# A change to a kernel

A Trainium2 kernel in Tile. Each change is traced through the code before it is run; then its result is given, and at the end why.

## The reference

~~~python
import jax, jax.numpy as jnp
from jax import lax
import numpy as np
D_MODEL = 1024
BATCH = 1
SEQ = 2048
DEPTH = 1
D_MIX = D_MODEL
HEAD_DIM = 64
D_CONV = D_MIX // 4
CONV_GROUPS = D_CONV // HEAD_DIM
D_SGU = D_MIX // 4
SGU_HEADS = D_SGU // HEAD_DIM
D_SB = D_MIX - D_CONV - D_SGU
SB_HEADS = D_SB // HEAD_DIM
D_IN = 2 * D_CONV + 2 * D_SGU + 3 * D_SB
CONV_K = 31
CHUNK = 128
Q_BLOCK = 128
FFN_CONV_K = 3
D_FF = ((8 * D_MODEL // 3 + 127) // 128) * 128
EPS = 1e-6
kernel_name = "hybrid_conv_sgu_stickbreak_block"
def _rms(x):
    xf = x.astype(jnp.float32)
    return xf * lax.rsqrt(jnp.mean(xf * xf, axis=-1, keepdims=True) + EPS)
def rmsnorm(x, g):
    return (_rms(x) * g.astype(jnp.float32)).astype(x.dtype)
def layernorm(x, g, b):
    xf = x.astype(jnp.float32)
    mu = jnp.mean(xf, axis=-1, keepdims=True)
    var = jnp.mean(jnp.square(xf - mu), axis=-1, keepdims=True)
    y = (xf - mu) * lax.rsqrt(var + EPS)
    return (y * g.astype(jnp.float32) + b.astype(jnp.float32)).astype(x.dtype)
def causal_dwconv(x, w, b):
    c = x.shape[-1]
    k = w.shape[0]
    y = lax.conv_general_dilated(
        x, w[:, None, :].astype(x.dtype), window_strides=(1,), padding=[(k - 1, 0)],
        dimension_numbers=("NWC", "WIO", "NWC"), feature_group_count=c)
    return y + b.astype(x.dtype)
def conformer_conv(a_val, a_gate, conv_w, conv_b, ln_g, ln_b):
    h = a_val * jax.nn.sigmoid(a_gate)
    h = causal_dwconv(h, conv_w, conv_b)
    h = layernorm(h, ln_g, ln_b)
    return jax.nn.silu(h)
def chunked_sgu(u, v, ln_g, ln_b, w_s, b_s):
    bsz, s, c = u.shape
    u = jax.nn.gelu(u, approximate=False)
    v = layernorm(jax.nn.gelu(v, approximate=False), ln_g, ln_b)
    v = v.reshape(bsz, s // CHUNK, CHUNK, SGU_HEADS, HEAD_DIM)
    mask = jnp.tril(jnp.ones((CHUNK, CHUNK), dtype=bool))
    ws = jnp.where(mask[None], w_s, 0.0).astype(v.dtype)
    mixed = jnp.einsum("hts,bnshd->bnthd", ws, v)
    mixed = mixed + b_s.T.astype(v.dtype)[None, None, :, :, None]
    return u * mixed.reshape(bsz, s, c)
def stick_breaking_attention(q, k, v):
    bsz, s, h, d = q.shape
    scale = d ** -0.5
    q = q.transpose(0, 2, 1, 3)
    k = k.transpose(0, 2, 1, 3)
    v = v.transpose(0, 2, 1, 3)
    outs = []
    for i in range(s // Q_BLOCK):
        q0 = i * Q_BLOCK
        n = q0 + Q_BLOCK
        qb = q[:, :, q0:n]
        kb = k[:, :, :n]
        vb = v[:, :, :n]
        z = jnp.einsum("bhqd,bhkd->bhqk", qb, kb).astype(jnp.float32) * scale
        t_pos = q0 + jnp.arange(Q_BLOCK)[:, None]
        s_pos = jnp.arange(n)[None, :]
        mask = s_pos < t_pos
        log_1m_beta = jnp.where(mask, -jax.nn.softplus(z), 0.0)
        log_beta = -jax.nn.softplus(-z)
        log_a = log_beta + lax.cumsum(log_1m_beta, axis=3, reverse=True) - log_1m_beta
        a = jnp.where(mask, jnp.exp(log_a), 0.0)
        outs.append(jnp.einsum("bhqk,bhkd->bhqd", a.astype(vb.dtype), vb))
    o = jnp.concatenate(outs, axis=2).transpose(0, 2, 1, 3)
    return o.reshape(bsz, s, h * d)
def setup_inputs(seed: int = 0) -> dict:
    key = jax.random.key(seed)
    ks = jax.random.split(key, 20)
    f32 = jnp.float32
    def nrm(k, shape, scale):
        return jax.random.normal(k, shape, f32) * scale
    return {
        "x": nrm(ks[0], (BATCH, SEQ, D_MODEL), 1.0),
        "g_mix": 1.0 + nrm(ks[1], (DEPTH, D_MODEL), 0.02),
        "w_in": nrm(ks[2], (DEPTH, D_MODEL, D_IN), D_MODEL ** -0.5),
        "conv_w": nrm(ks[3], (DEPTH, CONV_K, D_CONV), CONV_K ** -0.5),
        "conv_b": nrm(ks[4], (DEPTH, D_CONV), 0.02),
        "conv_ln_g": 1.0 + nrm(ks[5], (DEPTH, D_CONV), 0.02),
        "conv_ln_b": nrm(ks[6], (DEPTH, D_CONV), 0.02),
        "sgu_ln_g": 1.0 + nrm(ks[7], (DEPTH, D_SGU), 0.02),
        "sgu_ln_b": nrm(ks[8], (DEPTH, D_SGU), 0.02),
        "sgu_w": nrm(ks[9], (DEPTH, SGU_HEADS, CHUNK, CHUNK), 0.5 * CHUNK ** -0.5),
        "sgu_b": 1.0 + nrm(ks[10], (DEPTH, SGU_HEADS, CHUNK), 0.02),
        "g_out": 1.0 + nrm(ks[11], (DEPTH, D_MIX), 0.02),
        "w_out": nrm(ks[12], (DEPTH, D_MIX, D_MODEL), D_MIX ** -0.5),
        "g_ffn": 1.0 + nrm(ks[13], (DEPTH, D_MODEL), 0.02),
        "w_up": nrm(ks[14], (DEPTH, D_MODEL, 2 * D_FF), D_MODEL ** -0.5),
        "ffn_conv_w": nrm(ks[15], (DEPTH, FFN_CONV_K, 2 * D_FF), FFN_CONV_K ** -0.5),
        "ffn_conv_b": nrm(ks[16], (DEPTH, 2 * D_FF), 0.02),
        "w_down": nrm(ks[17], (DEPTH, D_FF, D_MODEL), D_FF ** -0.5),
        "g_final": 1.0 + nrm(ks[18], (D_MODEL,), 0.02),
    }
def reference(x, g_mix, w_in, conv_w, conv_b, conv_ln_g, conv_ln_b, sgu_ln_g, sgu_ln_b,
              sgu_w, sgu_b, g_out, w_out, g_ffn, w_up, ffn_conv_w, ffn_conv_b, w_down,
              g_final):
    bsz, s, _ = x.shape
    splits = np.cumsum([D_CONV, D_CONV, D_SGU, D_SGU, D_SB, D_SB]).tolist()
    for l in range(DEPTH):
        h = rmsnorm(x, g_mix[l])
        p = h @ w_in[l]
        a_val, a_gate, b_u, b_v, c_q, c_k, c_v = jnp.split(p, splits, axis=-1)
        y_a = conformer_conv(a_val, a_gate, conv_w[l], conv_b[l], conv_ln_g[l], conv_ln_b[l])
        y_b = chunked_sgu(b_u, b_v, sgu_ln_g[l], sgu_ln_b[l], sgu_w[l], sgu_b[l])
        hs = (bsz, s, SB_HEADS, HEAD_DIM)
        y_c = stick_breaking_attention(c_q.reshape(hs), c_k.reshape(hs), c_v.reshape(hs))
        y = jnp.concatenate([_rms(y_a), _rms(y_b), _rms(y_c)], axis=-1)
        y = (y * g_out[l].astype(jnp.float32)).astype(x.dtype)
        x = x + y @ w_out[l]
        h = rmsnorm(x, g_ffn[l])
        up = causal_dwconv(h @ w_up[l], ffn_conv_w[l], ffn_conv_b[l])
        gate, val = jnp.split(up, 2, axis=-1)
        x = x + (jax.nn.silu(gate) * val) @ w_down[l]
    return rmsnorm(x, g_final)
_first_inputs = setup_inputs
def setup_inputs(seed=0):
    import zlib
    import numpy as np
    out = dict(_first_inputs(seed))
    spreads = {}
    factors = {'g_mix': 2.998,
     'conv_b': 4.015,
     'conv_ln_g': 5.863,
     'conv_ln_b': 7.034,
     'sgu_ln_g': 8.0,
     'sgu_ln_b': 8.0,
     'sgu_b': 8.0,
     'g_out': 3.72,
     'g_ffn': 4.728,
     'ffn_conv_b': 4.954,
     'g_final': 2.903}
    for name, (base, spread) in spreads.items():
        noise = np.random.default_rng([zlib.crc32(name.encode()), seed]).standard_normal(out[name].shape)
        drawn = base * np.exp(spread * noise) if base else spread * noise
        out[name] = __import__('jax').numpy.asarray(drawn.astype(out[name].dtype))
    for name, factor in factors.items():
        out[name] = (out[name] * factor).astype(out[name].dtype)
    return out
_narrow_inputs = setup_inputs
def setup_inputs(seed=0):
    out = dict(_narrow_inputs(seed))
    wider = {'conv_ln_g': 4.39,
     'conv_ln_b': 3.75,
     'sgu_ln_g': 12.0,
     'sgu_ln_b': 12.0,
     'sgu_b': 5.39,
     'g_final': 3.26}
    for name, times in wider.items():
        mean = out[name].mean()
        out[name] = (mean + times * (out[name] - mean)).astype(out[name].dtype)
    return out
_drawn_inputs = setup_inputs
def setup_inputs(seed=0):
    import zlib
    import numpy as np
    out = dict(_drawn_inputs(seed))
    spreads = {}
    factors = {}
    for name, (base, spread) in spreads.items():
        noise = np.random.default_rng([zlib.crc32(name.encode()), seed]).standard_normal(out[name].shape)
        drawn = base * np.exp(spread * noise) if base else spread * noise
        out[name] = __import__('jax').numpy.asarray(drawn.astype(out[name].dtype))
    for name, factor in factors.items():
        out[name] = (out[name] * factor).astype(out[name].dtype)
    return out
~~~

## The kernel

This version passes the check below. Parts that the changes do not touch are left out, as marked.

~~~python
from contextlib import ExitStack
import concourse.bass as bass
import concourse.tile as tile
from concourse import mybir
from concourse.masks import make_identity
from concourse._compat import with_exitstack
F32 = mybir.dt.float32
F32R = mybir.dt.float32r
AF = mybir.ActivationFunctionType
ALU = mybir.AluOpType
PSUM = bass.MemoryType.PSUM
DRAM = bass.MemoryType.DRAM
P = 128
EPS = 1e-6
NEG = -1.0e30
# ... lines 16 to 39 left out
):
    nc = tc.nc
    V, G, A, T = nc.vector, nc.gpsimd, nc.scalar, nc.tensor
    S, D = x.shape[1], x.shape[2]
    KD = D // P
    HALF = S // 2
    NTH = HALF // P
    CONV_K = conv_w.shape[1]
    HALO = CONV_K - 1
    D_FF = w_down.shape[1]
    NF = D_FF // P
    NPAIR = 4
    NKB = S // P
    NQ = S // 512
    KH = KD // 2
    xt = x[0].rearrange("(n p) d -> n p d", p=P)
# ... lines 56 to 58 left out
    w_out_r = w_out[0].rearrange("(k p) c -> k p c", p=P)
    w_down_r = w_down[0].rearrange("(k p) c -> k p c", p=P)
    cpool = ctx.enter_context(tc.tile_pool(name="cpool", bufs=1))
    dpool = ctx.enter_context(tc.tile_pool(name="dpool", bufs=1, space=DRAM))
    qh_d = dpool.tile([NPAIR, P, S], F32R, tag="qh_d", name="qh_d")
    ql_d = dpool.tile([NPAIR, P, S], F32R, tag="ql_d", name="ql_d")
# ... lines 65 to 128 stand in the diff
    convb_c = vec1[:, 24:26]
    convw_c = vec1[:, 26:88]
    sgub_c = vec1[:, 88:92]
    def rstd(dst, ms, tmp):
        V.tensor_scalar(tmp, ms, EPS, None, op0=ALU.add)
        G.tensor_tensor(dst, tmp, mhalf[:, : ms.shape[-1]], op=ALU.pow)
    def mm3(ps, lh, ll, rh, rl, start, stop):
        T.matmul(ps, lh, rh, start=start, stop=False)
        T.matmul(ps, lh, rl, start=False, stop=False)
        T.matmul(ps, ll, rh, start=False, stop=stop)
    def split_pool(hi, lo, src):
        A.copy(hi, src)
        G.tensor_tensor(lo, src, hi, op=ALU.subtract)
    cl, cr = ExitStack(), ExitStack()
    def pool(stack, name, bufs, side="left", space=None):
        kw = {"space": space} if space is not None else {}
        return stack.enter_context(tc.tile_pool(name=name, bufs=bufs, side=side, **kw))
    gp = pool(cl, "gp", 1)
    ep = pool(cl, "ep", 2)
    bp = pool(cl, "bp", 4)
    sp = pool(cl, "sp", 4)
# ... lines 150 to 164 stand in the diff
        wsr = bp.tile([P, 4, P], F32, tag="b4", name="wsr")
        nc.sync.dma_start(wsr, sgu_w[0].rearrange("h t s -> t h s"))
        wsm = bp.tile([P, 4, P], F32, tag="b4", name="wsm")
        for h in range(4):
            G.affine_select(
# ... lines 170 to 176 stand in the diff
        V.tensor_tensor(
            wst_l.rearrange("p h t -> p (h t)"), pt,
            wst_h.rearrange("p h t -> p (h t)"), op=ALU.subtract,
        )
    def load_x(hf, ch):
        hs = []
        for j in range(4):
            xi = xp.tile([P, D], F32, tag="xi", name="xi")
            nc.sync.dma_start(xi, xt[hf * NTH + ch * 4 + j])
            hs.append(xi)
        return hs
    def norm_x(hs):
        for xi in hs:
            junk = bp.tile([P, D], F32, tag="b4", name="junk")
            ms = sp.tile([P, 1], F32, tag="ms", name="ms")
            A.activation(junk, xi, AF.Square, scale=1.0 / 32.0, accum_out=ms)
            tm = sp.tile([P, 1], F32, tag="tm", name="tm")
# ... lines 194 to 197 left out
        hi = hp.tile([P, KD, 512], F32R, tag="hTh", name="hTh")
        lo = hp.tile([P, KD, 512], F32R, tag="hTl", name="hTl")
        for k in range(KD):
            pt = tp.tile([P, 512], F32, tag="tp", name="ptn")
# ... lines 202 to 223 left out
        ps = pj.tile([P, 512], F32, tag="pj", name="pjt")
        cs = slice(ct * P, (ct + 1) * P)
# ... lines 226 to 232 left out
        ps = pj.tile([P, 512], F32, tag="pj", name="pjd")
        ts_ = slice(jj * P, (jj + 1) * P)
# ... lines 235 to 244 left out
            st = sp.tile([P, 6], F32, tag="st", name="st")
            V.bn_stats(st, src[:, j, :])
            V.bn_aggr(mv[:, j, :], st)
        tm = sp.tile([P, 4], F32, tag="tm4", name="tm4")
# ... lines 249 to 261 left out
    def branch_rms(y):
        ms = sp.tile([P, 4], F32, tag="ms4", name="ms4")
        for j in range(4):
            jk = bp.tile([P, 256], F32, tag="jk", name="jk", bufs=1)
            A.activation(
                jk, y[:, j, :], AF.Square, scale=1.0 / 16.0, accum_out=ms[:, j : j + 1]
            )
        tm = sp.tile([P, 4], F32, tag="tm4", name="tm4b")
        rs = sp.tile([P, 4], F32, tag="rs4", name="rs4b")
        rstd(rs, ms, tm)
        for j in range(4):
# ... lines 273 to 279 stand in the diff
                )
            row = row0 + t
            yh = ep.tile([P, 512], F32R, tag="eh", name="yh")
            yl = ep.tile([P, 512], F32R, tag="el", name="yl")
            A.mul(yh, pt, gout_c[:, row : row + 1])
            V.scalar_tensor_tensor(
                yl, pt, gout_c[:, row : row + 1], yh, op0=ALU.mult, op1=ALU.subtract
            )
            dma32(yh_d[row, :, tok0 : tok0 + 512], yh)
            dma32(yl_d[row, :, tok0 : tok0 + 512], yl)
    def conv_steps(cvs):
        for t in range(2):
# ... lines 292 to 298 left out
            for kk in range(1, CONV_K):
                V.scalar_tensor_tensor(
                    cv, glu[:, t, kk : kk + HALF],
                    convw_c[:, 2 * kk + t : 2 * kk + t + 1], cv,
                    op0=ALU.mult, op1=ALU.add,
                )
                yield
    def advance(gen, n):
        for _ in range(n):
            next(gen, None)
# ... lines 309 to 315 stand in the diff
                    T.transpose(
                        pt[:, jj, t * P : (t + 1) * P], cvs[t][:, j * P : (j + 1) * P],
                        ident,
                    )
            A.copy(xc[:, 2 * j2 : 2 * j2 + 2, :], pt)
        ya = bp.tile([P, 4, 256], F32, tag="b4", name="ya")
        layernorm(ya, xc, clng, clnb)
# ... lines 323 to 329 stand in the diff
        vh = bp.tile([P, 4, 4, 64], F32R, tag="b4", name="vh")
        vl = bp.tile([P, 4, 4, 64], F32R, tag="b4", name="vl")
        vnv = vn.rearrange("p n (h d) -> p h n d", h=4)
        split_pool(vh, vl, vnv)
        return vh, vl
    def branch_b_tail(uv, vh, vl, hf, q4):
        pm = mp.tile([P, 4, 4, 64], F32, tag="mp", name="pm")
        for h in range(4):
            mm3(pm[:, h], wst_h[:, h, :], wst_l[:, h, :], vh[:, h], vl[:, h], True, True)
        yb = bp.tile([P, 4, 256], F32, tag="b4", name="yb")
        for h in range(4):
            hs_ = slice(h * 64, (h + 1) * 64)
            V.scalar_tensor_tensor(
                yb[:, :, hs_], pm[:, h], sgub_c[:, h : h + 1], uv[:, :, hs_],
# ... lines 344 to 358 stand in the diff
                pg = proj_t(w, 2 + t, hT[ch])
                sg = ep.tile([P, 512], F32, tag="sg", name="sg", bufs=1)
                A.activation(sg, pg, AF.Sigmoid)
                pv = proj_t(w, t, hT[ch])
                V.tensor_tensor(
# ... lines 364 to 371 stand in the diff
        uvs = []
        for q4 in range(2):
            uv = bp.tile([P, 4, 512], F32, tag="uv", name="uv", bufs=2)
            for j in range(4):
# ... lines 376 to 381 stand in the diff
            for ct in range(NPAIR):
                for ch in range(2):
                    ps = proj_t(w, ct, hT[ch])
                    eh = ep.tile([P, 512], F32R, tag="eh", name="eh")
                    el = ep.tile([P, 512], F32R, tag="el", name="el")
                    A.copy(eh, ps)
                    V.tensor_tensor(el, ps, eh, op=ALU.subtract)
# ... lines 389 to 400 stand in the diff
            if hf == 0 and j == 2:
                xs = load_x(1, 0)
                norm_x(xs)
            if hf == 0 and j == 4:
                nxt.append(transpose_x(xs))
                xs = load_x(1, 1)
                norm_x(xs)
            ps = proj_d(w, hT[j // 4], j % 4)
            vt = ep.tile([P, NPAIR, 4, 64], F32R, tag="vt", name="vt", bufs=2)
            psv = ps.rearrange("p (a b d) -> p a b d", a=NPAIR, b=2)
            A.copy(vt[:, :, 0:4:3, :], psv)
            for b in range(2):
                V.tensor_tensor(
                    vt[:, :, 1 + b, :], psv[:, :, b, :], vt[:, :, 3 * b, :],
# ... lines 415 to 426 stand in the diff
    ap_ = pool(cr, "ap", 1, "right")
    tp2 = pool(cr, "tp2", 3, "right")
    zp = pool(cr, "zp", 2, "right", space=PSUM)
    atp = pool(cr, "atp", 2, "right", space=PSUM)
# ... lines 431 to 437 stand in the diff
    otp = pool(cl, "otp", 2, space=PSUM)
    gffn_b = wo.tile([P, D], F32, tag="gffn_b", name="gffn_b")
    wo_h, wo_l = [], []
    def load_wo(f):
        raw = xo.tile([P, D], F32, tag="xo", name="rawo")
        nc.sync.dma_start(raw, w_out_r[f])
# ... lines 444 to 448 left out
    def store_blocks(n, he, ho):
        dst = hc_d[n // NTH, :, (n % NTH) // 2]
        b11, b21 = he[:, 0:512], he[:, 512:1024]
        b12, b22 = ho[:, 0:512], ho[:, 512:1024]
        nc.sync.dma_start(dst[0], b11)
        nc.sync.dma_start(dst[1], b21)
        nc.sync.dma_start(dst[2], b22)
        t3 = xo.tile([P, 512], F32, tag="t3", name="t3", bufs=1)
        G.tensor_tensor(t3, b22, b12, op=ALU.subtract)
        G.tensor_tensor(b12, b12, b11, op=ALU.subtract)
        G.tensor_tensor(b22, b22, b12, op=ALU.subtract)
        G.tensor_tensor(b21, b21, b22, op=ALU.subtract)
        nc.sync.dma_start(dst[3], b22)
# ... lines 462 to 519 stand in the diff
        qB = kv.tile([P, 512], F32R, tag="qB", name="qB")
        dma32(qA[0:64], qh_d[pr, 0:64, t_s])
        dma32(qA[64:128], ql_d[pr, 0:64, t_s])
        dma32(qB[0:64], ql_d[pr, 64:128, t_s])
        dma32(qB[64:128], qh_d[pr, 64:128, t_s])
        return qA, qB
# ... lines 526 to 550 left out
    def front(p, kc, hd, j):
        if kc not in p.kv:
            p.kv[kc] = load_kv(kc, p.pr)
        kt, kL = p.kv[kc][hd], p.kv[kc][2]
        qt = p.q[hd]
        diag = kc == p.qs
        hr = slice(64 * hd, 64 * hd + 64)
# ... lines 558 to 564 stand in the diff
        om = ap_.tile([P, 513], F32, tag="om", name="om", bufs=10)
        be = ap_.tile([P, 512], F32, tag="be", name="be", bufs=10)
        A.activation(om[:, :w_], pz[:, :w_], AF.Sigmoid, scale=-0.125)
        A.activation(be[:, :w_], pz[:, :w_], AF.Sigmoid, scale=0.125)
        if diag:
            V.memset(om[:, w_ : w_ + 1], 1.0)
# ... lines 571 to 581 left out
    def transpose_a(p, kc, hd, b, a4):
        j0 = b if kc == p.qs else 0
        c_ = slice(j0 * P, 512)
        pt = atp.tile([P, 512], F32, tag="atp", name="pat")
# ... lines 586 to 594 left out
    def times_v(p, kc, hd, b, ah, al, c_):
# ... lines 596 to 599 left out
        first = kc == p.qs and b == 0
        T.matmul(po[:, c_], vb, ah[:, c_], start=first, stop=False)
        T.matmul(po[:, c_], vb, al[:, c_], start=False, stop=kc == 0 and b == 3)
    def finish_pair(p, sq):
        pr = p.pr
        yp = tp2.tile([P, 512], F32, tag="tmp", name="yp", bufs=2)
        tmp = tp2.tile([P, 512], F32, tag="tmp", name="tmp", bufs=2)
        for hd in range(2):
            hr = slice(64 * hd, 64 * hd + 64)
            other = slice(64 * (1 - hd), 64 * (1 - hd) + 64)
            A.copy(tmp[hr], p.po[hd][other])
            V.tensor_tensor(yp[hr], p.po[hd][hr], tmp[hr], op=ALU.add)
        ych = yc.tile([P, 512], F32R, tag="ych", name="ych")
        ycl = yc.tile([P, 512], F32R, tag="ycl", name="ycl")
# ... lines 614 to 625 stand in the diff
            T.matmul(
                pq[:, j : j + 1], sq[:, j * P : (j + 1) * P], ones, start=True, stop=True
            )
        rc = yb_.tile([P, 4], F32, tag="rc", name="rc")
        rct = yb_.tile([P, 4], F32, tag="rct", name="rct")
        V.tensor_scalar(rct, pq[:, :4], 1.0 / 512.0, EPS, op0=ALU.mult, op1=ALU.add)
        G.tensor_tensor(rc, rct, mhalf[:, :4], op=ALU.pow)
        return rc
    units = [
        (qs, pr, kc, hd)
        for qs in range(NQ)
        for pr in range(NPAIR)
        for kc in range(qs, -1, -1)
# ... lines 639 to 650 stand in the diff
            qs, pr, kc, hd = units[u]
            if (qs, pr) not in pairs:
                pairs[qs, pr] = Pair(qs, pr)
            a4s.setdefault(u, []).append(front(pairs[qs, pr], kc, hd, j))
            if s_ == 0:
# ... lines 656 to 661 stand in the diff
            parts_t[u, b] = transpose_a(pairs[qs, pr], kc, hd, b, a4s[u])
        if 0 <= s_ - LAG_V < 4 * NU:
            u, b = divmod(s_ - LAG_V, 4)
            qs, pr, kc, hd = units[u]
            p = pairs[qs, pr]
            times_v(p, kc, hd, b, *parts_t.pop((u, b)))
# ... lines 668 to 686 stand in the diff
    r3 = pool(cr, "r3", 2, "right")
    sm = pool(cr, "sm", 6, "right")
    s3 = pool(cr, "s3", 2, "right")
    halo = s3.tile([P, 2 * NF, 2], F32, tag="halo", name="halo", bufs=1)
    def small(dt=F32, nm="sm"):
        return sm.tile([P, 512], dt, tag="sm", name=nm)
    def raw_tile(i):
        return r3.tile([P, D], F32, tag=f"raw{i}", name=f"raw{i}")
    def v4(t):
        return t.rearrange("p (k c) -> p k c", k=4)
    def w_parts(src, nm):
        hi = wu.tile([P, KH, P], F32R, tag="wuh", name=f"wh{nm}")
        lo = wu.tile([P, KH, P], F32R, tag="wul", name=f"wl{nm}")
        split_pool(hi, lo, src)
        return hi, lo
    def up_weights(f):
        raw = []
        for s_ in range(2):
            r_ = raw_tile(s_).rearrange("p (k c) -> p k c", k=KD)
            c0 = s_ * D_FF + f * P
# ... lines 707 to 711 left out
        V.tensor_tensor(s1, a21, a22, op=ALU.add)
        V.tensor_tensor(s2, s1, a11, op=ALU.subtract)
        yield w_parts(a11, "11")
        yield w_parts(a12, "12")
        V.tensor_tensor(a12, a12, s2, op=ALU.subtract)
        yield w_parts(a12, "4")
        yield w_parts(s2, "2")
        V.tensor_tensor(a11, a11, a21, op=ALU.subtract)
# ... lines 720 to 725 stand in the diff
    cl.close()
    cl = ExitStack()
    th = pool(cl, "th", 56)
    wk = pool(cl, "wk", 8)
    ups = pool(cl, "ups", 8, space=PSUM)
    def bank(nm):
# ... lines 732 to 744 stand in the diff
                for j in range(4):
                    T.transpose(
                        pt[:, j * P : (j + 1) * P], st[j][:, k * P : (k + 1) * P], ident
                    )
                hi, lo = t_tile("thh"), t_tile("thl")
                A.copy(hi, pt)
                V.tensor_tensor(lo, pt, hi, op=ALU.subtract)
                parts.append((hi, lo))
            yield parts
    def add(dst, ps, other):
        V.tensor_tensor(dst, ps, other, op=ALU.add)
# ... lines 756 to 758 left out
    def up_quad(hf, f, parts, blocks, hook):
        us = []
        for s_ in range(2):
            u = wk.tile([P, 2 + HALF], F32, tag="wk", name=f"u{s_}")
# ... lines 763 to 791 left out
        for s_ in range(2):
# ... lines 793 to 795 left out
            t_ = wk.tile([P, 2 + HALF], F32, tag="wk", name=f"t{s_}")[:, :HALF]
# ... lines 797 to 806 left out
        V.tensor_tensor(gv[1], gv[0], gv[1], op=ALU.mult)
        return gv[1]
    PRODUCTS = [
        (0, "11", ((0, 0), (0, 1), (1, 0), (1, 1))),
        (1, "21", ((0, 0),)),
        (6, "22", ((0, 1),)),
        (5, "3", ((1, 0), (1, 1))),
        (3, "1", ((0, 1), (1, 1))),
# ... lines 815 to 856 stand in the diff
            if t_ is not None:
                dst.append(t_)
    def act_parts(hf, sb, m):
# ... lines 860 to 866 stand in the diff
                    "f p t -> p f t"
                ),
            )
            hi = wu.tile([P, KH, P], F32R, tag="wuh", name="sah")[:, :n, :]
            lo = wu.tile([P, KH, P], F32R, tag="wul", name="sal")[:, :n, :]
            A.copy(hi, ar)
# ... lines 873 to 879 stand in the diff
            if i >= len(hblk):
                take(hgen, hblk, i + 1 - len(hblk))
            return hblk[i]
        d_gen, d_w = down_weights(PRODUCTS[0][1]), []
        order = [r_ * NFH + f for f in range(NFH) for r_ in range(2)]
        e = None
        for qi, f in enumerate(order):
            nxt = []
# ... lines 888 to 899 left out
            f0 = f - NFH
# ... lines 901 to 903 left out
            d_ = wk.tile([P, 2 + HALF], F32, tag="wk", name="d_")
# ... lines 905 to 917 left out
            a_ = wk.tile([P, 2 + HALF], F32, tag="wk", name="acc")[:, :D]
# ... lines 919 to 957 left out
                ms = s3.tile([P, 2], F32, tag="ms", name="msf")
# ... lines 959 to 963 left out
                tm = s3.tile([P, 1], F32, tag="tm", name="tmf")
# ... lines 965 to 981 left out
def kernel(**inputs):
# ... lines 983 to 989 left out
    for name in _INS:
        a = _np.ascontiguousarray(inputs[name])
        arrays[f"in_{name}_dram"] = a
        args.append(
            nc.dram_tensor(
                f"in_{name}_dram", a.shape, _mybir.dt.from_np(a.dtype), kind="ExternalInput"
            ).ap()
        )
# ... lines 998 to 1004 stand in the diff
    return got[0]
~~~

## The check

Each version is built for the chip and then run in the instruction-level simulator with its race detector on. The run must end, and the outputs must be finite and agree with the reference within bounds. A version can fail by a data race, a semaphore race, a deadlock, NaN or inf, wrong values, a read of memory that it has not written, or a refusal by the build. The simulator fills memory that was never written with NaN and refuses most reads of bytes that still belong to an earlier tile. Tile gives a tile its slot at its first write; tiles of one tag take their slots in the order in which the code first writes them, while other ready work may be reordered; a deadlock over slots is found when the kernel is built. The race detector takes semaphore waits and drains, with what follows from them, as order. Queue order serves between TensorE's matmuls and transposes, except in the row-tile case below; on another engine it does not order a compute instruction's write after an earlier compute instruction's read, whatever the distance. It also counts as data races, when nothing orders them, two engines on one PSUM bank and 32-partition quadrant, reads included; two matmuls from different row tiles of one tiling mode into one bank and quadrant; and two Pool instructions in which different Q7 cores both read or both write the same 16 partitions, the cores being counted from each operand's start partition. A wait on an engine's compute instruction covers its earlier compute instructions. Most reads of SBUF or PSUM bytes last written under another tensor's name are refused, padding included.

## Change 1, to the kernel above

~~~diff
--- before.py
+++ after.py
@@ -65,64 +65,22 @@
     kh_d = dpool.tile([NPAIR, P, S], F32R, tag="kh_d", name="kh_d")
     kl_d = dpool.tile([NPAIR, P, S], F32R, tag="kl_d", name="kl_d")
     v_d = dpool.tile([NKB, P, NPAIR * 256], F32R, tag="v_d", name="v_d")
-    yh_d = dpool.tile([4, P, S], F32R, tag="yh_d", name="yh_d")
-    yl_d = dpool.tile([4, P, S], F32R, tag="yl_d", name="yl_d")
+    yh_d = dpool.tile([8, P, S], F32R, tag="yh_d", name="yh_d")
+    yl_d = dpool.tile([8, P, S], F32R, tag="yl_d", name="yl_d")
     x1_d = dpool.tile([NKB, P, D], F32, tag="x1_d", name="x1_d")
     NFH = NF // 2
     s_d = dpool.tile([2, 7, NFH, P, 512], F32, tag="s_d", name="s_d")
+    wd_d = dpool.tile([4, P, NFH, 512], F32, tag="wd_d", name="wd_d")
     hc_d = dpool.tile([2, 7, 4, P, 512], F32, tag="hc_d", name="hc_d")
     def dma32(dst, src):
         nc.sync.dma_start(dst.bitcast(F32), src.bitcast(F32))
     ident = cpool.tile([P, P], F32, tag="ident", name="ident")
-    make_identity(nc, ident)
     ident_r = cpool.tile([P, P], F32R, tag="ident_r", name="ident_r")
-    V.tensor_copy(ident_r, ident)
     mask_r = cpool.tile([P, P], F32R, tag="mask_r", name="mask_r")
     mhalf = cpool.tile([P, 16], F32, tag="mhalf", name="mhalf")
-    V.memset(mhalf, -0.5)
     ones = cpool.tile([P, 1], F32, tag="ones", name="ones")
-    V.memset(ones, 1.0)
     vec1 = cpool.tile([P, 92], F32, tag="vec1", name="vec1")
     vec2 = cpool.tile([P, 176], F32, tag="vec2", name="vec2")
-    rffn = cpool.tile([P, NKB], F32, tag="rffn", name="rffn")
-    with tc.tile_pool(name="ini", bufs=1) as ini, tc.tile_pool(
-        name="inips", bufs=2, space=PSUM
-    ) as inips:
-        mf = ini.tile([P, P], F32, tag="mf", name="mf")
-        V.memset(mf, NEG)
-        m2 = ini.tile([P, P], F32, tag="m2", name="m2")
-        G.affine_select(
-            out=m2, in_=mf, pattern=[[1, P]], compare_op=ALU.is_ge,
-            fill=0.0, base=0, channel_multiplier=-1,
-        )
-        V.tensor_copy(mask_r, m2)
-        r1 = ini.tile([92, P], F32, tag="r1", name="r1")
-        for row, src in (
-            (0, g_mix), (8, g_ffn), (16, g_out), (24, conv_b),
-        ):
-            n = src.shape[1] // P
-            nc.sync.dma_start(r1[row : row + n], src[0].rearrange("(k p) -> k p", p=P))
-        nc.sync.dma_start(r1[26:88], conv_w[0].rearrange("k (t p) -> (k t) p", p=P))
-        nc.sync.dma_start(r1[88:92], sgu_b[0])
-        pt = inips.tile([P, 512], F32, tag="ip", name="pt1")
-        T.transpose(pt[:, :92], r1, ident[:92, :92])
-        V.tensor_copy(vec1, pt[:, :92])
-        for h in range(2):
-            r2 = ini.tile([88, P], F32, tag="r2", name=f"r2_{h}")
-            if h == 0:
-                nc.sync.dma_start(
-                    r2, ffn_conv_w[0, 0:2].rearrange("j (c p) -> (j c) p", p=P)
-                )
-            else:
-                nc.sync.dma_start(
-                    r2[:44], ffn_conv_w[0, 2].rearrange("(c p) -> c p", p=P)
-                )
-                nc.sync.dma_start(
-                    r2[44:88], ffn_conv_b[0].rearrange("(c p) -> c p", p=P)
-                )
-            pt = inips.tile([P, 512], F32, tag="ip", name=f"pt2_{h}")
-            T.transpose(pt[:, :88], r2, ident[:88, :88])
-            V.tensor_copy(vec2[:, 88 * h : 88 * h + 88], pt[:, :88])
     gmix_c = vec1[:, 0:8]
     gffn_c = vec1[:, 8:16]
     gout_c = vec1[:, 16:24]
@@ -150,15 +108,55 @@
     xp = pool(cl, "xp", 4)
     tp = pool(cl, "tp", 2, space=PSUM)
     mp = pool(cl, "mp", 1, space=PSUM)
+    bt = pool(cr, "bt", 1, "right", space=PSUM)
     hp = pool(cr, "hp", 2, "right")
     wp = pool(cr, "wp", 5, "right")
     rp = pool(cr, "rp", 2, "right")
-    pj = pool(cr, "pj", 4, "right", space=PSUM)
+    pj = pool(cr, "pj", 3, "right", space=PSUM)
     wst_h = gp.tile([P, 4, P], F32R, tag="wst_h", name="wst_h")
     wst_l = gp.tile([P, 4, P], F32R, tag="wst_l", name="wst_l")
     glu = gp.tile([P, 2, HALO + HALF], F32, tag="glu", name="glu")
     lnc = [gp.tile([P, 256], F32, tag=f"ln{n}", name=f"ln{n}") for n in range(4)]
     clng, clnb, slng, slnb = lnc
+    def constants():
+        make_identity(nc, ident)
+        V.tensor_copy(ident_r, ident)
+        V.memset(mhalf, -0.5)
+        V.memset(ones, 1.0)
+        mf = bp.tile([P, P], F32, tag="b4", name="mf")
+        V.memset(mf, NEG)
+        m2 = bp.tile([P, P], F32, tag="b4", name="m2")
+        G.affine_select(
+            out=m2, in_=mf, pattern=[[1, P]], compare_op=ALU.is_ge,
+            fill=0.0, base=0, channel_multiplier=-1,
+        )
+        V.tensor_copy(mask_r, m2)
+        r1 = bp.tile([92, P], F32, tag="b4", name="r1")
+        for row, src in ((0, g_mix), (8, g_ffn), (16, g_out), (24, conv_b)):
+            n = src.shape[1] // P
+            nc.sync.dma_start(r1[row : row + n], src[0].rearrange("(k p) -> k p", p=P))
+        nc.sync.dma_start(r1[26:88], conv_w[0].rearrange("k (t p) -> (k t) p", p=P))
+        nc.sync.dma_start(r1[88:92], sgu_b[0])
+        pt = bt.tile([P, 512], F32, tag="bt", name="pt1")
+        T.transpose(pt[:, :92], r1, ident[:92, :92])
+        V.tensor_copy(vec1, pt[:, :92])
+    def ffn_constants():
+        for h in range(2):
+            r_ = bp.tile([88, P], F32, tag="b4", name="r_")
+            if h == 0:
+                nc.sync.dma_start(
+                    r_, ffn_conv_w[0, 0:2].rearrange("j (c p) -> (j c) p", p=P)
+                )
+            else:
+                nc.sync.dma_start(
+                    r_[:44], ffn_conv_w[0, 2].rearrange("(c p) -> c p", p=P)
+                )
+                nc.sync.dma_start(
+                    r_[44:88], ffn_conv_b[0].rearrange("(c p) -> c p", p=P)
+                )
+            pt = bt.tile([P, 512], F32, tag="bt", name="pt2")
+            T.transpose(pt[:, :88], r_, ident[:88, :88])
+            V.tensor_copy(vec2[:, 88 * h : 88 * h + 88], pt[:, :88])
     def branch_constants():
         for t_, src in zip(lnc, (conv_ln_g, conv_ln_b, sgu_ln_g, sgu_ln_b)):
             nc.sync.dma_start(t_, src[0].partition_broadcast(P))
@@ -170,7 +168,7 @@
                 out=wsm[:, h, :], in_=wsr[:, h, :], pattern=[[-1, P]],
                 compare_op=ALU.is_ge, fill=0.0, base=0, channel_multiplier=1,
             )
-        pt = tp.tile([P, 512], F32, tag="tp", name="ptw")
+        pt = bt.tile([P, 512], F32, tag="bt", name="ptw")
         for h in range(4):
             T.transpose(pt[:, h * P : (h + 1) * P], wsm[:, h, :], ident)
         A.copy(wst_h.rearrange("p h t -> p (h t)"), pt)
@@ -273,7 +271,7 @@
             V.tensor_scalar(y[:, j, :], y[:, j, :], rs[:, j : j + 1], None, op0=ALU.mult)
     def store_t(src, row0, tok0):
         for t in range(2):
-            pt = tp.tile([P, 512], F32, tag="tp", name="pst")
+            pt = bt.tile([P, 512], F32, tag="bt", name="pst")
             for j in range(4):
                 T.transpose(
                     pt[:, j * P : (j + 1) * P], src[:, j, t * P : (t + 1) * P], ident
@@ -309,7 +307,7 @@
     def branch_a_tail(cvs, hf, q4):
         xc = bp.tile([P, 4, 256], F32, tag="b4", name="xc")
         for j2 in range(2):
-            pt = tp.tile([P, 2, 256], F32, tag="tp", name="pta")
+            pt = bt.tile([P, 2, 256], F32, tag="bt", name="pta")
             for jj in range(2):
                 j = q4 * 4 + j2 * 2 + jj
                 for t in range(2):
@@ -323,7 +321,7 @@
         A.activation(xc, ya, AF.Sigmoid)
         G.tensor_tensor(ya, ya, xc, op=ALU.mult)
         branch_rms(ya)
-        store_t(ya, 0, hf * HALF + q4 * 512)
+        return lambda: store_t(ya, 0, hf * HALF + q4 * 512)
     def branch_b_norm(uv):
         vn = uv[:, :, 256:512]
         layernorm(vn, vn, slng, slnb)
@@ -344,15 +342,43 @@
                 op0=ALU.add, op1=ALU.mult,
             )
         branch_rms(yb)
-        store_t(yb, 2, hf * HALF + q4 * 512)
+        return lambda: store_t(yb, 2, hf * HALF + q4 * 512)
+    def down_blocks():
+        for f in range(NFH):
+            r0 = xp.tile([P, D], F32, tag="xi", name="wd0")
+            r1 = xp.tile([P, D], F32, tag="xi", name="wd1")
+            nc.sync.dma_start(r0, w_down_r[f])
+            nc.sync.dma_start(r1, w_down_r[NFH + f])
+            b11, b12, b21, b22 = r0[:, 0:512], r0[:, 512:D], r1[:, 0:512], r1[:, 512:D]
+            t3 = xp.tile([P, D], F32, tag="xi", name="wd3")[:, 0:512]
+            G.tensor_tensor(t3, b22, b12, op=ALU.subtract)
+            G.tensor_tensor(b12, b12, b11, op=ALU.subtract)
+            G.tensor_tensor(b22, b22, b12, op=ALU.subtract)
+            G.tensor_tensor(b21, b21, b22, op=ALU.subtract)
+            for i, t_ in enumerate((b12, b22, t3, b21)):
+                nc.sync.dma_start(wd_d[i, :, f, :], t_)
+            yield
+    xs = load_x(0, 0)
+    constants()
     V.memset(glu[:, :, 0:HALO], 0.0)
-    xs = load_x(0, 0)
     norm_x(xs)
     hT = [transpose_x(xs)]
     w = load_w(0)
     xs = load_x(0, 1)
     norm_x(xs)
     hT.append(transpose_x(xs))
+    wd_gen = down_blocks()
+    later = []
+    def after(n, fn):
+        later.append([n, fn])
+    def tick():
+        for e in list(later):
+            e[0] -= 1
+            if e[0] <= 0:
+                later.remove(e)
+                e[1]()
+    def put_off_store(fn, n):
+        after(n, fn)
     for hf in range(2):
         for ch in range(2):
             for t in range(2):
@@ -364,8 +390,10 @@
                     glu[:, t, HALO + ch * 512 : HALO + (ch + 1) * 512], pv, sg,
                     op=ALU.mult,
                 )
+                tick()
         if hf == 0:
             branch_constants()
+            ffn_constants()
         cvs = []
         conv = conv_steps(cvs)
         w = load_w(512)
@@ -376,6 +404,7 @@
                 ps = proj_d(w, hT[q4], j)
                 A.activation(uv[:, j, :], ps, AF.Gelu)
                 advance(conv, 2)
+                tick()
             uvs.append((uv, *branch_b_norm(uv)))
         for c0, hd, ld in ((1536, kh_d, kl_d), (1024, qh_d, ql_d)):
             w = load_w(c0)
@@ -389,12 +418,12 @@
                     t0 = hf * HALF + ch * 512
                     dma32(hd[ct, :, t0 : t0 + 512], eh)
                     dma32(ld[ct, :, t0 : t0 + 512], el)
-                    advance(conv, 3)
+                    advance(conv, 2 if c0 == 1536 else 3)
+                    if hf == 0 and ch == 1:
+                        advance(wd_gen, 2 if ct < 2 else 1)
+                    tick()
                     if c0 == 1536 and ct in (0, 2) and ch == 1:
-                        branch_b_tail(*uvs[ct // 2], hf, ct // 2)
-        advance(conv, 62)
-        if hf == 0:
-            V.tensor_copy(glu[:, :, 0:HALO], glu[:, :, HALF : HALF + HALO])
+                        after(3, branch_b_tail(*uvs[ct // 2], hf, ct // 2))
         w = load_w(2048)
         nxt = []
         for j in range(NTH):
@@ -415,12 +444,20 @@
                     op=ALU.subtract,
                 )
             dma32(v_d[hf * NTH + j], vt.rearrange("p a b d -> p (a b d)"))
-            if j in (2, 5):
-                branch_a_tail(cvs, hf, j // 4)
+            advance(conv, 2)
+            tick()
+            if j == 3:
+                advance(conv, 62)
+                if hf == 0:
+                    V.tensor_copy(glu[:, :, 0:HALO], glu[:, :, HALF : HALF + HALO])
+            if j in (3, 6):
+                after(3, branch_a_tail(cvs, hf, j // 4))
         if hf == 0:
             w = load_w(0)
             nxt.append(transpose_x(xs))
             hT = nxt
+    while later:
+        tick()
     cr.close()
     cr = ExitStack()
     kv = pool(cr, "kv", 2, "right")
@@ -431,7 +468,7 @@
     cl.close()
     cl = ExitStack()
     wo = pool(cl, "wo", 1)
-    yc = pool(cl, "yc", 6)
+    yc = pool(cl, "yc", 2)
     yb_ = pool(cl, "yb_", 2)
     xo = pool(cl, "xo", 2)
     opp = pool(cl, "opp", 2, space=PSUM)
@@ -462,58 +499,58 @@
         nc.sync.dma_start(dst[4], t3)
         nc.sync.dma_start(dst[5], b12)
         nc.sync.dma_start(dst[6], b21)
-    def out_proj(qs, ycs, rc):
+    def out_loads(n):
+        ts_ = slice(n * P, (n + 1) * P)
+        x1 = xo.tile([P, D], F32, tag="xo", name="x1")
+        nc.sync.dma_start(x1, xt[n])
+        t = []
+        for src, tag in ((yh_d, "yh"), (yl_d, "yl")):
+            y = yb_.tile([P, 8, P], F32R, tag=tag, name=tag)
+            for f in (0, 4):
+                dma32(y[:, f : f + 4], src[f : f + 4, :, ts_].rearrange("f p t -> p f t"))
+            t.append(y)
+        return x1, *t
+    def out_proj(qs, rc):
         even = None
+        nxt = out_loads(qs * 4)
         for j in range(4):
             n = qs * 4 + j
-            x1 = xo.tile([P, D], F32, tag="xo", name="x1")
-            nc.sync.dma_start(x1, xt[n])
-            yh = yb_.tile([P, 4, P], F32R, tag="yabh", name="yabh")
-            yl = yb_.tile([P, 4, P], F32R, tag="yabl", name="yabl")
-            ts_ = slice(n * P, (n + 1) * P)
-            dma32(yh, yh_d[:, :, ts_].rearrange("f p t -> p f t"))
-            dma32(yl, yl_d[:, :, ts_].rearrange("f p t -> p f t"))
-            js = slice(j * P, (j + 1) * P)
+            x1, yh, yl = nxt
             for nh in range(2):
                 cs = slice(nh * 512, (nh + 1) * 512)
-                ps = opp.tile([P, 512], F32, tag="opp", name="pab")
-                for f in range(4):
-                    mm3(
-                        ps, yh[:, f, :], yl[:, f, :], wo_h[f][:, cs], wo_l[f][:, cs],
-                        f == 0, f == 3,
-                    )
-                    if f < 3:
-                        yield
-                V.tensor_tensor(x1[:, cs], ps, x1[:, cs], op=ALU.add)
-                yield
-                ps = opp.tile([P, 512], F32, tag="opp", name="pc")
-                for f in range(4):
-                    mm3(
-                        ps, ycs[f][0][:, js], ycs[f][1][:, js],
-                        wo_h[4 + f][:, cs], wo_l[4 + f][:, cs], f == 0, f == 3,
-                    )
-                    if f < 3:
-                        yield
-                V.scalar_tensor_tensor(
-                    x1[:, cs], ps, rc[:, j : j + 1], x1[:, cs],
-                    op0=ALU.mult, op1=ALU.add,
-                )
-                if nh == 1:
-                    nc.sync.dma_start(x1_d[n], x1)
-                    h = xo.tile([P, D], F32, tag="h", name="h")
-                    ms = yb_.tile([P, 1], F32, tag="ms", name="ms2")
-                    A.activation(h, x1, AF.Square, scale=1.0 / 32.0, accum_out=ms)
-                    tm = yb_.tile([P, 1], F32, tag="tm", name="tm2")
-                    r = yb_.tile([P, 1], F32, tag="r", name="r_ffn")
-                    rstd(r, ms, tm)
-                    V.scalar_tensor_tensor(
-                        h, x1, r, gffn_b, op0=ALU.mult, op1=ALU.mult
-                    )
-                    if j % 2 == 0:
-                        even = h
+                if nh == 1 and j < 3:
+                    nxt = out_loads(n + 1)
+                for g in range(2):
+                    ps = opp.tile([P, 512], F32, tag="opp", name="pab")
+                    for f in range(4 * g, 4 * g + 4):
+                        mm3(
+                            ps, yh[:, f, :], yl[:, f, :], wo_h[f][:, cs], wo_l[f][:, cs],
+                            f % 4 == 0, f % 4 == 3,
+                        )
+                        if f % 4 < 3:
+                            yield
+                    if g == 0:
+                        V.tensor_tensor(x1[:, cs], ps, x1[:, cs], op=ALU.add)
                     else:
-                        store_blocks(n, even, h)
-                yield
+                        V.scalar_tensor_tensor(
+                            x1[:, cs], ps, rc[:, j : j + 1], x1[:, cs],
+                            op0=ALU.mult, op1=ALU.add,
+                        )
+                    if nh == 1 and g == 1:
+                        nc.sync.dma_start(x1_d[n], x1)
+                        h = xo.tile([P, D], F32, tag="h", name="h")
+                        ms = yb_.tile([P, 1], F32, tag="ms", name="ms2")
+                        A.activation(h, x1, AF.Square, scale=1.0 / 32.0, accum_out=ms)
+                        tm = yb_.tile([P, 1], F32, tag="tm", name="tm2")
+                        r = yb_.tile([P, 1], F32, tag="r", name="r_ffn")
+                        rstd(r, ms, tm)
+                        G.tensor_scalar(h, x1, r, 1.0, op0=ALU.mult, op1=ALU.mult)
+                        G.tensor_tensor(h, h, gffn_b, op=ALU.mult)
+                        if j % 2 == 0:
+                            even = h
+                        else:
+                            store_blocks(n, even, h)
+                    yield
     def load_q(qs, pr):
         t_s = slice(qs * 512, (qs + 1) * 512)
         qA = kv.tile([P, 512], F32R, tag="qA", name="qA")
@@ -558,7 +595,9 @@
         w_ = P * (j + 1) if diag else 512
         j_s = slice(j * P, (j + 1) * P)
         pz = zp.tile([P, 512], F32, tag="zp", name="pz")
-        T.matmul(pz[:, :w_], qt[:, j_s], kt[:, :w_], start=True, stop=False)
+        anchor[0] = T.matmul(
+            pz[:, :w_], qt[:, j_s], kt[:, :w_], start=True, stop=False
+        )
         T.matmul(pz[:, :w_], qt[hr, j_s], kL[hr, :w_], start=False, stop=not diag)
         if diag:
             T.matmul(pz[:, w_ - P : w_], ident_r, mask_r, start=False, stop=True)
@@ -614,12 +653,14 @@
         gc = gout_c[:, 4 + pr : 5 + pr]
         A.mul(ych, yp, gc)
         V.scalar_tensor_tensor(ycl, yp, gc, ych, op0=ALU.mult, op1=ALU.subtract)
+        t_s = slice(p.qs * 512, (p.qs + 1) * 512)
+        dma32(yh_d[4 + pr, :, t_s], ych)
+        dma32(yl_d[4 + pr, :, t_s], ycl)
         if pr == 0:
             A.square(sq, yp)
         else:
             A.square(tmp, yp)
             V.tensor_tensor(sq, sq, tmp, op=ALU.add)
-        return ych, ycl
     def rms_c(sq):
         pq = opp.tile([P, 512], F32, tag="opp", name="pq")
         for j in range(4):
@@ -639,12 +680,14 @@
         for hd in range(2)
     ]
     pairs = {}
-    ycs, sqs = {}, {}
+    anchor = [None]
+    sqs = {}
     filler = iter(())
     debt = 0.0
     LAG_T, LAG_V = 7, 9
     NU = len(units)
     a4s, parts_t = {}, {}
+    start_fill = None
     for s_ in range(4 * NU + LAG_V):
         if s_ < 4 * NU:
             u, j = divmod(s_, 4)
@@ -656,6 +699,16 @@
                 nc.sync.dma_start(gffn_b, g_ffn[0].partition_broadcast(P))
             if s_ < 24 and s_ % 3 == 0:
                 load_wo(s_ // 3)
+        if s_ == start_fill:
+            q_done = max(sqs)
+            filler = out_proj(q_done, rms_c(sqs[q_done]))
+        qs = units[min(s_ // 4, NU - 1)][0]
+        if s_ < 4 * NU:
+            debt += 1.08 * 64.0 / (32 * (qs + 1))
+        while debt >= 1.0:
+            with tc.issue_after(anchor[0].ins):
+                next(filler, None)
+            debt -= 1.0
         if 0 <= s_ - LAG_T < 4 * NU:
             u, b = divmod(s_ - LAG_T, 4)
             qs, pr, kc, hd = units[u]
@@ -668,19 +721,13 @@
             if kc == 0 and hd == 1 and b == 3:
                 if pr == 0:
                     sqs[qs] = yb_.tile([P, 512], F32, tag="sq", name="sq", bufs=1)
-                    ycs[qs] = []
-                ycs[qs].append(finish_pair(p, sqs[qs]))
+                finish_pair(p, sqs[qs])
                 if pr == NPAIR - 1:
                     for _ in filler:
                         pass
-                    filler = out_proj(qs, ycs[qs], rms_c(sqs[qs]))
-        qs = units[min(s_ // 4, NU - 1)][0]
-        if s_ < 4 * NU:
-            debt += 1.4 * 64.0 / (32 * (qs + 1))
-        while debt >= 1.0:
-            next(filler, None)
-            debt -= 1.0
-    last = filler
+                    filler = iter(())
+                    start_fill = s_ + 3
+    last = out_proj(NQ - 1, rms_c(sqs[NQ - 1]))
     cr.close()
     cr = ExitStack()
     wu = pool(cr, "wu", 8, "right")
@@ -720,6 +767,20 @@
         yield w_parts(a11, "3")
         yield w_parts(s1, "1")
         yield w_parts(a22, "22")
+    def stage_h(hf, b, narrow):
+        if narrow:
+            st = [small(nm="hst") for _ in range(4)]
+            for j in range(4):
+                nc.sync.dma_start(st[j], hc_d[hf, b, j])
+            return st
+        st = []
+        for j in (0, 2):
+            t_ = wk.tile([P, 2 + HALF], F32, tag="wk", name="hst2")[:, :HALF]
+            t_ = t_.rearrange("p (j c) -> p j c", j=2)
+            nc.sync.dma_start(t_, hc_d[hf, b, j : j + 2].rearrange("j p c -> p j c"))
+            st += [t_[:, 0, :], t_[:, 1, :]]
+        return st
+    first_block = stage_h(0, 0, True)
     up_parts = list(up_weights(0))
     for _ in last:
         pass
@@ -732,13 +793,12 @@
         return ups.tile([P, 512], F32, tag="ups", name=nm)
     def t_tile(nm):
         return th.tile([P, 512], F32R, tag="t", name=nm)
-    def h_blocks(hf):
+    def h_blocks(hf, first=None):
+        staged = [first] if first else []
         for b in range(7):
-            st = []
-            for j in range(4):
-                t_ = small(nm="hst")
-                nc.sync.dma_start(t_, hc_d[hf, b, j])
-                st.append(t_)
+            while len(staged) < min(7, b + (3 if hf == 0 else 1)):
+                staged.append(stage_h(hf, len(staged), hf == 1))
+            st = staged[b]
             parts = []
             for k in range(KH):
                 pt = bank("pth")
@@ -815,42 +875,23 @@
         (4, "2", ((0, 1), (1, 0), (1, 1))),
         (2, "4", ((1, 0),)),
     ]
+    DIRECT = {"11": (0, 0), "21": (NFH, 0), "22": (NFH, 512)}
+    COMBINED = {"1": 0, "2": 1, "3": 2, "4": 3}
     def down_weights(tb):
-        for f in range(NFH):
-            lo_, hi_ = slice(0, 512), slice(512, 1024)
-            need = {
-                "11": (lo_, None), "21": (None, lo_), "22": (None, hi_),
-                "3": (hi_, hi_), "1": (slice(0, 1024), None),
-                "2": (slice(0, 1024), hi_), "4": (slice(0, 1024), slice(0, 1024)),
-            }[tb]
-            t = []
-            for r_ in range(2):
-                if need[r_] is None:
-                    t.append(None)
-                    continue
-                t_ = raw_tile(r_)
-                nc.sync.dma_start(t_[:, need[r_]], w_down_r[r_ * NFH + f, :, need[r_]])
-                t.append(t_)
-            def sub(dst, a, b):
-                V.tensor_tensor(dst, a, b, op=ALU.subtract)
-                return dst
-            if tb == "11":
-                src = t[0][:, lo_]
-            elif tb == "21":
-                src = t[1][:, lo_]
-            elif tb == "22":
-                src = t[1][:, hi_]
-            elif tb == "3":
-                src = sub(t[1][:, hi_], t[1][:, hi_], t[0][:, hi_])
+        for f0 in range(0, NFH, 2):
+            n = min(2, NFH - f0)
+            t_ = raw_tile(f0 // 2 % 2).rearrange("p (f c) -> p f c", f=2)[:, :n, :]
+            if tb in DIRECT:
+                r_, c0 = DIRECT[tb]
+                src = w_down_r[r_ + f0 : r_ + f0 + n, :, c0 : c0 + 512]
+                src = src.rearrange("f p c -> p f c")
             else:
-                src = sub(t[0][:, hi_], t[0][:, hi_], t[0][:, lo_])
-                if tb != "1":
-                    src = sub(t[1][:, hi_], t[1][:, hi_], src)
-                if tb == "4":
-                    src = sub(t[1][:, lo_], t[1][:, lo_], src)
-            hi, lo = t_tile("dwh"), t_tile("dwl")
-            split_pool(hi, lo, src)
-            yield hi, lo
+                src = wd_d[COMBINED[tb], :, f0 : f0 + n, :]
+            nc.sync.dma_start(t_, src)
+            for i in range(n):
+                hi, lo = t_tile("dwh"), t_tile("dwl")
+                split_pool(hi, lo, t_[:, i, :])
+                yield hi, lo
     def take(gen, dst, n):
         for _ in range(n):
             t_ = next(gen, None)
@@ -860,7 +901,7 @@
         parts = []
         for f0 in (0, 4, 8):
             n = min(4, NFH - f0)
-            ar = v4(small(nm="ar"))[:, :n, :]
+            ar = v4(th.tile([P, 512], F32, tag="t", name="ar"))[:, :n, :]
             nc.sync.dma_start(
                 ar,
                 s_d[hf, sb, f0 : f0 + n, :, m * P : (m + 1) * P].rearrange(
@@ -873,7 +914,7 @@
             V.tensor_tensor(lo, ar, hi, op=ALU.subtract)
             parts += [(hi[:, i, :], lo[:, i, :]) for i in range(n)]
         return parts
-    hgen = h_blocks(0)
+    hgen = h_blocks(0, first_block)
     hblk = []
     for hf in range(2):
         def blocks(i):
@@ -998,7 +1039,7 @@
     for i, (shape, dtype) in enumerate(_OUTS):
         dt = _mybir.dt.from_np(_np.dtype(dtype))
         args.append(nc.dram_tensor(f"out_{i}_dram", shape, dt, kind="ExternalOutput").ap())
-    with _tile.TileContext(nc) as tc:
+    with _tile.TileContext(nc, schedule_with_timeline_sim=True) as tc:
         kernel_body(tc, *args)
     r = _run(nc, [arrays], core_ids=[0])
     got = tuple(r.results[0][f"out_{i}_dram"] for i in range(len(_OUTS)))
~~~

### Trace

1. The diff, in order.
 - `yh_d`/`yl_d` grow to 8 rows. `wd_d` [4,P,11,512] is new DRAM. `rffn` and the `ini`/`inips` setup block go.
 - PSUM pool `bt` (1) is added and `pj` goes from 4 to 3. `constants()` and `ffn_constants()` use tags `b4` and `bt`.
 - `ptw`, `pst` and `pta` move from `tp` to `bt`.
 - The branch tails return lambdas, run later by `after`/`tick`.
 - `down_blocks` uses tag `xi` and writes `wd_d`.
 - Conv pacing changes; the halo copy and the branch A calls move to j = 3 and 6.
 - `yc` goes from 6 to 2. `out_loads` and a new `out_proj` arrive, with `G` operations on `h`. `anchor`, `issue_after` and `start_fill` are added.
 - `finish_pair` writes rows 4..7 of `yh_d`/`yl_d`.
 - `stage_h` uses tags `sm`/`wk`. `down_weights` reads `wd_d`. `ar` moves to tag `t`. The scheduler gets a flag.

2. PSUM banks. In phase 1, `tp` takes 2, `mp` holds 4*4*64*4 = 4096 bytes = 2 banks, `bt` 1 and `pj` 3, making 8. The attention phase keeps `zp` 2, `atp` 2, `opp` 2, `otp` 2, also 8. The `bt` tiles are used strictly one after another, each read out before the next in the code.

3. Constants. Are `vec1`, `ident` or `mhalf` read before they are written? `constants()` stands before `norm_x(xs)`, the first user of `mhalf` through `rstd`. `gmix_c` is only a view taken earlier. `r1` gets rows 0..25 from four loads, 26..87 and 88..91, so all 92 rows read by the transpose are written. `r_` gets 88 rows in both trips (88, or 44+44). `vec2` is filled during hf = 0, before phase 3. `rffn` has no printed reader; the left-out lines cannot be checked.

4. Deferred stores and the four `b4` slots. After the q4 loop, vh0, vl0, vh1 and vl1 hold all four. The first `branch_b_tail` writes `yb` only after `pm` is complete, so vh0/vl0 are releasable. It is registered at ct 0, ch 1 after that trip's `tick()`. The ticks at (1,0), (1,1), (2,0) fire it, before the second tail at (2,1). The second fires at c0 = 1024, (0,0). Neither wait contains a printed `b4` tile that needs more than the free slots.

5. Branch A: the call at j = 3 stores at the tick of j = 6, ahead of the second call in the same trip. During this, `norm_x` at j = 4 uses `junk`, with three slots left. The j = 6 store fires at j = 7 and then two glu ticks of hf = 1; in hf = 1 `while later: tick()` empties the list before `cr.close()`. `bt` is therefore still open.

6. Conv. The steps before the V loop number 2*8 + 2*8 + 3*8 = 56. Four trips ask for 8 more, and `advance(conv, 62)` at j = 3 exhausts the generator whatever the hidden setup yields. `cvs[0]` and `cvs[1]` are complete before `branch_a_tail(cvs, hf, j // 4)`, with j//4 = 0 then 1. The halo copy follows every conv read in program order, and the next glu writes come later.

7. `down_blocks`. NF = 22, NFH = 11. The advances are 2+2+1+1 for each c0, twice, giving 12: eleven trips and one exhausted `next`. Each trip takes three `xi` of four, released after its own stores; the earlier `xs` are already transposed. Algebra: b12' = b12-b11 (old "1"), b22' = b22-b12' (old "2"), t3 = original b22-b12 (old "3"), b21' = b21-b22' (old "4"). `COMBINED` maps 0,1,2,3 to exactly that enumeration. No swap.

8. The attention output. `finish_pair` writes `yh_d[4 + pr]` and `store_t` rows 0..3, so all eight rows exist for the 512 tokens before `out_proj(qs)` reads them, and Tile orders the DRAM tile accesses. The `g` loop uses f 0..3 unscaled, then 4..7 scaled by `rc`; start at f%4 == 0 and stop at 3 agree with the old two groups.

9. Could `q_done = max(sqs)` name the wrong block? The finish is at step s, `start_fill` = s+3. The next pair (1,0) ends 16 steps later, so `sqs` has not gained a key and its single `sq` slot is still the right one. For the last block, `start_fill` lies past the loop, and `last = out_proj(NQ - 1, ...)` takes it. `out_proj` has 4*2*2*4 = 64 yields; anything unused is drained by `for _ in filler`.

10. Slots there: two `x1` are live from nh = 1 on, with `xo` at 2 slots; the third is requested one j later, after the first has been consumed. `yh`/`yl` go the same way. `even` and `h` fill both `h` slots until `store_blocks`. Space: `yc` drops 24 KiB to 8, `yb_` gains 8 KiB, so the phase shrinks.

11. `issue_after(anchor[0].ins)`: `front` runs at s_ = 0, so the anchor exists. The edge goes from later filler matmuls to an earlier traced matmul, always forward in code order, so with the data dependencies alone it closes no cycle.

12. `G.tensor_scalar(h, x1, r, 1.0, ...)` and `G.tensor_tensor(h, h, gffn_b)` have SBUF operands only, all starting at partition 0, so each Q7 core stays on its own 16 partitions. The Trainium skill (GPSIMD Engine Reference) says program order does not bind cores across partitions, but none is crossed here.

13. `stage_h` wide: a [P,2,512] view of 1024 columns matches `hc_d[hf, b, j:j+2]`. With block b+2 staged ahead, at most three blocks = 6 `wk` tiles, plus two `u` tiles = 8 slots. This just fits; the `t` tiles of `up_quad` stand after. `first_block` uses 4 of 6 `sm`, in a pool that stays open.

14. `down_weights`: pairs f0 = 0,2..10, the last with n = 1, and reads only `[:, :n]`, so no unwritten half is used. `DIRECT` offsets (0,0), (11,0), (11,512) match b11, b21, b22.

15. `ar` in tag `t` (56 slots): is there a slot deadlock? Seven h blocks fill 7*8 = 56. In the down phase two weight sets need 44, leaving 12 for `ar`. The danger is h blocks of hf = 1 queued in the tag ahead of an `ar` whose reader must free the current weights. The lines deciding when these are taken are left out, so this stays open.

16. Weighing: no printed line shows a fault. The riskiest new access is the phase-two read of `yh_d` rows 4..7, closed by `dma32(yh_d[4 + pr, :, t_s], ych)` standing before `out_proj` in tracked DRAM. The residual risk is a build-time slot cycle in tag `t` or under the new scheduling flag. The forecast is that the version will pass.

Verdict before the run: it passes the check (chance of passing: 75 in 100).

### Result

The version passed the check.

## Why change 1 passed

A near version produced NaN or inf:

~~~text
NonfiniteError: hc_d_70 has 65536 nan elements, 100%
~~~

From that version to this one:

~~~diff
--- before.py
+++ after.py
@@ -727,6 +727,6 @@
                         pass
                     filler = iter(())
-                    start_fill = s_ + 3 if s_ < 4 * NU else s_
-    last = filler
+                    start_fill = s_ + 3
+    last = out_proj(NQ - 1, rms_c(sqs[NQ - 1]))
     cr.close()
     cr = ExitStack()
~~~

The easiest place to break is the hand-over of the last query block's projection. `start_fill` is tested near the top of the loop body, but it is set further down, after `finish_pair`, and `filler = iter(())` leaves `filler` an empty iterator at that moment.

With NU = 80 the loop ends at `s_` = 328. Blocks 0 to 2 finish at 40, 104 and 200, so 43, 107 and 203 are still reached. Block 3 finishes at 328 itself, and 331 never comes. The line that keeps this right is `last = out_proj(NQ - 1, rms_c(sqs[NQ - 1]))`, drained later by `for _ in last`.

The near version set `start_fill` to `s_` for that block, after that trip's test, and took `last = filler`, an empty iterator. `out_proj(3)` therefore never ran, and `store_blocks` never wrote `hc_d` for n = 12 to 15, that is `hc_d[1, :, 2]` and `hc_d[1, :, 3]`. The message's 65536 elements, all NaN, equal one 128 by 512 block. It names no index, so these blocks are the likely ones. The rule comes from the loop code; the NaN fill of unwritten memory comes from the check.

On a chip. No chip run of this version is shown, and a pass in the simulator leaves that open.

The trace in hindsight. The forecast was right. Step 9 decided it: it saw that the last `start_fill` falls past the loop and that the explicit `last = out_proj(NQ - 1, ...)` takes over. The near version confirms that this was the sensitive spot, although step 16 named the `yh_d` rows 4..7 as the riskiest access instead.

The recounts agree: 8 banks in both phases, 56 and then 64 conv advances asked for, 12 `down_blocks` advances, 64 yields, 56 `t` slots.

Step 15 rested on left-out lines and stayed open; step 3 left `rffn` open. The pass settles that the build finds no slot cycle in tag `t` and that the new scheduling flag builds.

To carry over. When generator work is started a few loop steps after its trigger, compute the trigger for the last block, compare it with the loop's final index and with whether the test precedes the assignment, and find the line that starts the leftover work.
